# A change to a kernel

A Trainium2 kernel in raw Bass. Each change is traced through the code before it is run; then its result is given, and at the end why.

## The inputs

From the reference program:

~~~python
D_MODEL = 1024
BATCH = 1
SEQ = 1024
DEPTH = 2
GRID_W = 64
CTX_LEN = 256
EPS = 1e-6
NEG = -1e30
Q_BLOCK = 128
ROPE_DIM = 64
ROPE_THETA = 10000.0
A_HEADS = 8
A_KV_HEADS = 2
A_HEAD_DIM = ROPE_DIM
A_WINDOW = 128
B_HEADS = 4
B_HEAD_DIM = ROPE_DIM
C_HEADS = 4
C_Q_RANK = 256
C_KV_RANK = 128
C_NOPE_DIM = 128
C_ROPE_DIM = ROPE_DIM
C_V_DIM = 128
D_HEADS = 8
D_HEAD_DIM = 64
D_WIN_ROWS = 8
D_WIN_COLS = 16
MIX_EVEN = A_HEADS * A_HEAD_DIM + B_HEADS * 2 * B_HEAD_DIM
MIX_ODD = C_HEADS * C_V_DIM + D_HEADS * D_HEAD_DIM
EVEN_SPLITS = (A_HEADS * A_HEAD_DIM, A_KV_HEADS * A_HEAD_DIM, A_KV_HEADS * A_HEAD_DIM, B_HEADS * 2 * B_HEAD_DIM, B_HEADS * 2 * B_HEAD_DIM, B_HEADS * 2 * B_HEAD_DIM, MIX_EVEN)
ODD_SPLITS = (C_Q_RANK, C_KV_RANK, C_ROPE_DIM, D_HEADS * D_HEAD_DIM, D_HEADS * D_HEAD_DIM, D_HEADS * D_HEAD_DIM, MIX_ODD)
IN_EVEN = sum(EVEN_SPLITS)
IN_ODD = sum(ODD_SPLITS)
DEPTH_2 = 1
PLE_DIM = 256
HEAD_DIM = 64
ATTN_WIDTH = D_MODEL // 2
SSM_GROUP = 16
def setup_inputs(seed=0):
    out = dict(first_inputs(seed))
    for name, value in second_inputs(seed + 1).items():
        if name != "x":
            out[name + "_2"] = value
    return out
def setup_inputs(seed=0):
    import zlib
    import numpy as np
    out = dict(_drawn_inputs(seed))
    spreads = {}
    factors = {'ev_norm_g': 8.0,
     'ev_b_ada': 3.395,
     'ev_a_sink': 8.0,
     'ev_b_lambda': 8.0,
     'ev_b_subln_g': 8.0,
     'od_norm_g': 8.0,
     'od_b_ada': 4.978,
     'od_c_q_norm_g': 8.0,
     'od_c_kv_norm_g': 8.0,
     'od_d_rpb': 8.0,
     'final_norm_g': 3.056,
     'mix_norm_2': 8.0,
     'q_norm_2': 8.0,
     'k_norm_2': 8.0,
     'lambda_re_2': 64.0,
     'lambda_im_2': 55.016,
     'log_dt_2': 57.976,
     'b_re_2': 64.0,
     'b_im_2': 64.0,
     'c_re_2': 64.0,
     'c_im_2': 64.0,
     'b_glu_2': 40.836,
     'ple_norm_2': 64.0,
     'p_2': 2.893,
     'w_ple_gate_2': 4.329,
     'w_ple_proj_2': 2.895}
    for name, (base, spread) in spreads.items():
        noise = np.random.default_rng([zlib.crc32(name.encode()), seed]).standard_normal(out[name].shape)
        drawn = base * np.exp(spread * noise) if base else spread * noise
        out[name] = jnp.asarray(drawn.astype(out[name].dtype))
    for name, factor in factors.items():
        out[name] = (out[name] * factor).astype(out[name].dtype)
    return out
~~~

## The kernel

This version passes the check below. Parts that the changes do not touch are left out, as marked.

~~~python
import math
from contextlib import ExitStack
import numpy as np
import concourse.bass as bass
from concourse import mybir
F32 = mybir.dt.float32
ACT = mybir.ActivationFunctionType
ALU = mybir.AluOpType
AX_X = mybir.AxisListType.X
P = 128
D = 1024
KC = D // P
# ... lines 13 to 18 left out
HD = 64
# ... lines 20 to 26 left out
def shape_constants():
# ... lines 28 to 43 left out
    key = np.arange(P)[None]
# ... lines 45 to 61 left out
class Ring:
    def __init__(self, tensor, banks, full, drained):
        self.tensor, self.banks, self.full, self.drained = tensor, banks, full, drained
        self.side, self.count, self.total = [], [], {"act": 0, "dve": 0}
    def new(self, side):
        self.total[side] += 1
        self.side.append(side)
        self.count.append(self.total[side])
        return len(self.side) - 1
    def bank(self, f):
        return self.tensor[:, self.banks[f % len(self.banks)], :]
    def wait_free(self, eng, f):
        if f >= len(self.banks):
            self.wait_drained(eng, f - len(self.banks))
    def wait_full(self, eng, f):
        eng.wait_ge(self.full, f + 1)
    def wait_drained(self, eng, f):
        eng.wait_ge(self.drained[self.side[f]], self.count[f])
    def written(self, ins):
        ins.then_inc(self.full, 1)
    def consumed(self, ins, f):
        ins.then_inc(self.drained[self.side[f]], 1)
def build(nc, io, out):
    x, ctx_in = io["x"][0], io["ctx"][0]
    ctx = ExitStack()
    with ctx:
        def sb(name, n, dt=F32):
            return ctx.enter_context(nc.sbuf_tensor(name, [P, n], dt))
        def sem(name):
            return ctx.enter_context(nc.semaphore(name))
# ... lines 92 to 118 left out
        ident = sb("ident", P)
# ... lines 120 to 131 left out
            if len(shape) == 2:
                v = v.rearrange("p (a b) -> p a b", a=shape[0])
            return v
        psum = ctx.enter_context(nc.psum_tensor("psum", [P, 8, 512], F32))
# ... lines 136 to 141 stand in the diff
        s_first = sem("conditions_loaded")
        s_scale = sem("first_scales_ready")
        s_half = sem("first_input_weights_half_loaded")
        s_row_sums = sem("row_combinations_ready")
# ... lines 146 to 170 left out
        s_table = sem("bias_tables_step")
        s_tables = sem("bias_tables_ready")
        s_sink = sem("sink_columns_ready")
        s_pexp = sem("pair_probabilities_ready")
# ... lines 175 to 180 stand in the diff
        s_inverse = {kind: sem(f"{kind}_sums_inverted") for kind in ACROSS}
        s_inverses = {kind: sem(f"{kind}_inverses_stored") for kind in ACROSS}
        s_mix = sem("combined_probabilities_ready")
        s_pad = sem("rpb_padded")
# ... lines 185 to 245 left out
        sums = cols(4).rearrange("p (i l) -> p i l", i=2)
# ... lines 247 to 272 left out
        def plan_ada_chunk(a):
            j = len(a["w"]) + (0 if a["part"] == "cols" else 4)
            step = {"n": None, "fill": None, "turned": []}
            if len(a["w"]) < a["chunks"]:
                first = a["layer"] == 0 and a["part"] == "cols"
# ... lines 278 to 293 left out
        def plan_groups(tiles, gain, modulated, by_columns=False):
# ... lines 295 to 297 left out
                g = {"tiles": tiles[at:at + n], "first": xn_count[0] + at, "after": None, "gain": gain, "mod": modulated,
                     "j": 1 if tiles[at] >= NT else 0, "by_columns": by_columns, "fills": [None] * KC, "planned": 0, "side": None}
# ... lines 300 to 317 left out
            r = {"kind": "norm", "tiles": [{"t": t, "x": new_x(), "rq": new_rms(), "xn": xn_count[0] + i}
                                           for i, t in enumerate(tiles)], "groups": gs, "jobs": jobs}
# ... lines 320 to 324 left out
        def plan_proj(src, k, ncols, kind, tiles, dst, side="dve", turns=0, lhs=None, gain=None, y=None, turned_by=None,
                      back=False, hooks=None, jobs={}, needs={}):
            n = new_weights(src, k, ncols)
            r = {"kind": kind, "w": n, "dst": dst, "turns": turns, "lhs": lhs or "h", "gain": gain, "y": y, "tiles": [],
                 "back": back}
# ... lines 330 to 343 left out
                r["tiles"].append(j)
# ... lines 345 to 386 left out
        def plan_seven(kind, src, tiles, dst, plain, pieces, sums_at, first_at, y=None, gain=None, back=False, turned_by=None):
            n = new_weights(src, KC, 512)
            turns = 0 if kind == "copy" else 4
            side = "dve" if kind == "rope" else "act"
            r = {"kind": kind, "w": n, "dst": dst, "turns": turns, "lhs": "h", "gain": gain, "y": y, "tiles": [], "back": back,
                 "plain": [], "seven": [], "slab": new_slab(n, pieces), "first_at": first_at}
# ... lines 393 to 398 left out
            if kind == "gate":
                first = len(y_free)
# ... lines 401 to 406 left out
                r["tiles"].append(j)
# ... lines 408 to 418 left out
                r["tiles"] += [a, b]
            if kind == "gate":
                y_free[first:] = [(s_stage, j["st"] + 1) for j in r["tiles"]]
# ... lines 422 to 460 left out
        def plan_direct(src, k, blocks, ntok, dst, rhs="h"):
            n = new_weights(src, k, src.shape[2])
            r = {"kind": "direct", "w": n, "dst": dst, "rhs": rhs, "fills": []}
            for b, c0 in enumerate(blocks):
                for t0 in range(0, ntok, 512):
                    m = main.new("act" if len(r["fills"]) % 2 else "dve")
# ... lines 467 to 471 left out
        def plan_pairs(kind, pairs, scale, asides=()):
            todo = list(asides)
            for at, u in enumerate(pairs):
                u["at"], u["g"] = at, pair_count[0]
                pair_count[0] += 1
                if u["first"]:
# ... lines 478 to 481 left out
                if kind not in ACROSS:
# ... lines 483 to 492 left out
                if kind in ACROSS:
                    assert chunk_count[0] % 2 == 0
                    cuts = [0, len(tiles)] if len(tiles) <= 8 else [0, len(tiles) - 8, len(tiles)]
                n = len(cuts) - 1
                for c in range(n):
                    ch = {"ring": turn, "c": chunk_count[0], "tiles": tiles[cuts[c]:cuts[c + 1]], "end": chunk_count[0] + 1}
# ... lines 499 to 506 stand in the diff
                    if kind in HALVES and c >= 2:
                        ch["ring"] = main
                    elif kind in HALVES:
                        ch["f"] = turn.new("dve" if c else "act")
                    else:
                        ch["f"] = turn.new("act" if c % 2 or (n == 3 and c == 2) or kind == "diff" else "dve")
# ... lines 513 to 518 stand in the diff
            def ask(nxt, at, every):
                if todo and at % every == 2:
                    a = todo[0]
                    nxt["aside"] = (a, plan_ada_chunk(a))
                    if len(a["steps"]) == a["chunks"] + 1:
                        todo.pop(0)
            if kind == "diff":
# ... lines 526 to 528 left out
                def number_piece(at, c):
                    if at < len(pairs) and c < len(pairs[at]["pieces"]):
                        for lane in (1, 0):
                            pairs[at]["pieces"][c]["m"][lane] = main.new("dve")
# ... lines 533 to 542 left out
            number_scores(pairs[0])
            for at, u in enumerate(pairs):
                if at + 1 < len(pairs):
                    nxt = pairs[at + 1]
                    number_scores(nxt)
# ... lines 548 to 555 stand in the diff
                    if at >= 2 and kind not in ACROSS:
                        pairs[at - 2]["back"] = main.new("dve")
            if kind in HALVES and kind not in ACROSS:
                for u in pairs[-2:]:
                    u["back"] = main.new("dve")
            assert not todo
            return {"kind": kind, "pairs": pairs, "scale": scale, "asides": list(asides),
                    "inverses": main.new("act") if kind in ACROSS else None}
        def plan_out_pairs(w_out, tiles, yT, src, dst, kind, gain, modulated, schedule, pieces, sums_at):
            ws = [new_weights(kview(w_out[:, 512 * j:512 * j + 512]), KC, 512) for j in range(2)]
            gs = plan_groups(tiles, gain, modulated, kind == "gated")
            for g in gs[1:] if kind == "gated" else ():
                g["side"] = "act"
            r = {"kind": kind, "w": ws, "yT": yT, "src": src, "dst": dst, "tiles": [], "groups": gs, "gated_here": False,
                 "jobs": planned([(place, gs[g], n) for place, g, n in schedule]), "pairs_out": [],
                 "slabs": [new_slab(n, p) for n, p in zip(ws, pieces)]}
            for i, t in enumerate(tiles):
                r["tiles"].append({"t": t, "m": [None, None], "x": new_x(), "xn": xn_count[0] + i, "rq": None, "rq2": None, "at": i,
                                   "turned": None})
            def turn_later(i):
                r["tiles"][i]["turned"] = turn.new("act")
# ... lines 577 to 583 left out
                pair = {"at": p, "tiles": r["tiles"][2 * p:2 * p + 2], "quads": [None, None]}
                r["pairs_out"].append(pair)
                for name in ("rq", "rq2") if kind == "final" else ("rq",):
                    for j in pair["tiles"]:
# ... lines 588 to 593 left out
                        for i, j in enumerate(pair["tiles"]):
# ... lines 595 to 625 left out
            r["tiles"] = [{"t": t, "m": main.new("dve"), "hook": None, "jobs": jobs.get(t, []), "now": now.get(t, []),
                           "needs": {4: gs[1], 8: gs[2]}.get(t)} for t in tiles]
            for j in r["tiles"]:
# ... lines 629 to 631 left out
                    r["tiles"][i]["f"] = turn.new("act")
                    r["tiles"][i]["st"] = new_stage(r["tiles"][i]["f"])
                if j["t"] >= 4:
                    number_turns(j["jobs"])
            weights[n]["last"] = r["tiles"][-1]["m"]
# ... lines 637 to 653 left out
            return local + [{"at": at, "k0": S, "w": L, "add": None}], tiles
# ... lines 655 to 679 left out
        at = lambda home, *cs: [home[:, c:c + 1024] for c in cs]
        columns = [at(RQ, 10240, 11264, 12288, 13312), at(RQ, 14336, 15360) + at(RX, 0, 1024)]
# ... lines 682 to 725 left out
        columns = [[RQ[:, 9216 + 1024 * i:10240 + 1024 * i] for i in range(4)],
                   [RQ[:, 13312 + 1024 * i:14336 + 1024 * i] for i in range(3)] + [RP[:, 6144:7168]]]
# ... lines 728 to 750 left out
        at = lambda home, *cs: [home[:, c:c + 1024] for c in cs]
        columns = [at(RX, 0, 1024) + at(RQ, 12288, 13312), at(RQ, 14336, 8192, 9216, 11264)]
# ... lines 753 to 806 left out
        for _ in range(4):
            ssm["send"].append((main.new("dve"), main.new("dve")))
            plan_gate()
        for _ in range(4):
# ... lines 811 to 816 left out
        for _ in range(4):
# ... lines 818 to 833 left out
        ple = {"kind": "ple", "w": [], "tiles": [], "pairs_ple": [], "slabs": [], "order": []}
# ... lines 835 to 839 left out
        ple["tiles"] = [{"t": t, "x": new_x(), "fg": [None, None], "fp": [None, None], "jobs": [[], []]} for t in tokens]
        for p in range(4):
            pair = {"at": p, "tiles": ple["tiles"][2 * p:2 * p + 2], "quads": [None, None]}
# ... lines 843 to 847 left out
                    for i, j in enumerate(pair["tiles"]):
# ... lines 849 to 856 left out
                        pair["tiles"][i]["fp"][c] = main.new("dve")
# ... lines 858 to 862 left out
        for i, st in enumerate(stages):
# ... lines 864 to 871 left out
            if i < out_even["tiles"][0]["x"]:
# ... lines 873 to 891 left out
        def pair_slot(st, u, lane):
            kind = st["kind"]
            i = 2 * (u["at"] % (2 if kind == "latent" else 3)) + lane
            if kind in ("window", "grid"):
                return RP[:, 848 * i:848 * i + 848]
            return RP[:, 1280 * i:1280 * i + 1280] if i < 4 else RX[:, 1280 * (i - 4):1280 * (i - 3)]
# ... lines 898 to 910 left out
                    for j in s["tiles"]:
# ... lines 912 to 925 left out
        last_norm = all_stages[1]["tiles"][-1]["xn"]
        row_m = RM[:, 0:1024]
        bank_o = psum[:, 7, :]
        def pair_turned(c):
            return RP[:, 5120 + c % 4 * 512:5632 + c % 4 * 512]
        def turned_half(ch, half):
            at = 5120 + ch["c"] % 4 * 512
            v = RP[:, at:at + P * len(ch["tiles"])].rearrange("p (i q) -> p i q", q=P)
# ... lines 934 to 952 left out
            t0, n = g["tiles"][0] * P, len(g["tiles"]) * P
# ... lines 954 to 995 left out
        def _(sp):
# ... lines 997 to 1018 left out
            for n, (i, c) in enumerate(ple["order"]):
                j = ple["tiles"][i]
                half = slice(512 * c, 512 * c + 512)
                sp.wait_ge(s_ple, n + 1)
                sp.dma_start(out[0, j["t"] * P:(j["t"] + 1) * P, half], x_slot(j["x"])[:, half]).then_inc(s_final[i % 4], 16)
            for r in range(4):
                sp.wait_ge(s_final[r], 32 * len(range(r, len(ple["tiles"]), 4)))
        @block.gpsimd
        def _(gp):
# ... lines 1028 to 1033 left out
            def store_x(j, dst):
                s = j["x"] % 4
                gp.dma_start(dst, x_slot(j["x"])).then_inc(s_xs[s], 16)
                xs_stored[s] += 16
            def load_y_and_gate(j):
                i, t = j["at"], j["t"]
                rows = slice(t * P, (t + 1) * P)
                if i >= 3:
                    turn.wait_full(gp, out_mix["tiles"][i - 3]["turned"])
# ... lines 1043 to 1065 left out
            for si, st in enumerate(stages):
                k = st["kind"]
                if k == "norm":
                    for j in st["tiles"]:
# ... lines 1070 to 1078 left out
                    for i, name in enumerate(("c_re_2", "c_im_2")):
                        c4 = io[name][0].rearrange("(h r t) c n -> h t r c n", h=2, t=2)
                        for half in range(2):
                            for two in range(2):
                                gp.dma_start(c_ordered[i, half, :, :, two, :], c4[half, two]).then_inc(s_order, 16)
# ... lines 1084 to 1096 left out
                elif k in PAIRS:
# ... lines 1098 to 1101 left out
                        gp.wait_ge(s_xn, out_odd["tiles"][-1]["xn"] + 1)
# ... lines 1103 to 1107 left out
                    def table_step(ins):
                        tables[0] += 1
                        ins.then_inc(s_table, 1)
                        return tables[0]
                    def build_tables(hp):
# ... lines 1113 to 1115 left out
                        gp.wait_ge(s_table, table_step(gp.tensor_scalar(rpb_rows, rpb_rows, HD ** 0.5, None, ALU.mult)))
# ... lines 1117 to 1127 left out
                    def sink_columns(u):
                        if u["at"] >= 3:
                            ch = ps[u["at"] - 3]["turns"][-1]
                            ch["ring"].wait_full(gp, ch["f"])
# ... lines 1132 to 1134 left out
                        gp.tensor_scalar(slots[:, 2 * (u["at"] % 3):2 * (u["at"] % 3) + 2, u["w"]],
                                         sink[:, 2 * u["hp"]:2 * u["hp"] + 2], 1.0, None, ALU.mult).then_inc(s_sink, 1)
# ... lines 1137 to 1200 left out
                    for j in st["tiles"]:
# ... lines 1202 to 1226 left out
                    ts = st["tiles"]
# ... lines 1228 to 1242 left out
                elif k == "ssm":
# ... lines 1244 to 1258 left out
                    def attention_step(ins):
                        products[0] += 1
                        ins.then_inc(s_att_step, 1)
# ... lines 1262 to 1301 left out
                    load_y_and_gate(out_mix["tiles"][0])
                    gp.dma_start(p_nat, io["p_2"][0, 0].rearrange("(t p) c -> p t c", p=P)).then_inc(s_p, 16)
                    store_gate(st["gates"][12])
                    for j in out_mix["tiles"][1:3]:
# ... lines 1306 to 1310 left out
                    ts = st["tiles"]
                    for i, j in enumerate(ts):
                        if i < 4:
                            gp.wait_ge(s_xn, out_mix["tiles"][4 + i]["xn"] + 1)
# ... lines 1315 to 1318 left out
        def _(pe):
# ... lines 1320 to 1328 left out
            def turn_groups(jobs):
                for g, k in jobs:
                    if k == 0:
                        pe.wait_ge(s_xn, g["first"] + len(g["tiles"]))
                    f = g["fills"][k]
                    turn.wait_free(pe, f)
                    for i in range(len(g["tiles"])):
# ... lines 1336 to 1343 left out
            def settle(fills=pending):
                for ring, f in fills:
                    ring.wait_drained(pe, f)
# ... lines 1347 to 1472 left out
                for j in st["tiles"][:4]:
# ... lines 1474 to 1480 left out
                for j in st["tiles"]:
# ... lines 1482 to 1490 left out
                        turn_stage(st, st["tiles"][i])
# ... lines 1492 to 1500 left out
            for si, st in enumerate(stages):
# ... lines 1502 to 1509 left out
                    unturned = (st, st["tiles"][-1])
                    later += [(turn, j["f"]) for j in st["tiles"][-2:]] + [(main, st["tiles"][-1]["m"])]
                elif k in ("gated", "final", "plain"):
                    pending += later
                    later.clear()
                    ts = st["tiles"]
# ... lines 1516 to 1520 left out
                            last = pe.transpose(turn.bank(f)[:, b * P:(b + 1) * P], y_tile(j["at"])[:, P * b:P * b + P], ident[:, :])
# ... lines 1522 to 1533 left out
                    for pair in st.get("pairs_out", []):
                        if pair["at"] == (0 if k == "final" else 1):
                            settle()
                        for c in range(2):
                            if pair["at"]:
# ... lines 1539 to 1542 left out
                                if st["gated_here"] and c == 0:
                                    for j in pair["tiles"]:
                                        turn.wait_drained(pe, j["turned"])
# ... lines 1546 to 1552 left out
                                for i, j in enumerate(pair["tiles"]):
# ... lines 1554 to 1559 left out
                            for i, j in enumerate(pair["tiles"]):
                                f = j["m"][c]
                                if st["gated_here"]:
                                    if c == 0:
                                        turn.wait_drained(pe, j["turned"])
# ... lines 1565 to 1628 left out
                elif k in PROJ:
# ... lines 1630 to 1657 left out
                        pending.append((turn, st["tiles"][-3]["f"]))
                        continue
                    if "seven" in st:
# ... lines 1661 to 1679 left out
                        continue
# ... lines 1681 to 1686 left out
                        fs = [(main, st["tiles"][-1]["m"])]
# ... lines 1688 to 1691 left out
                elif k in PAIRS:
# ... lines 1693 to 1696 left out
                    def scores(u, pieces):
                        for i in range(len(u["qk"])):
                            for pc in pieces:
                                keys = slice(pc["k0"], pc["k0"] + pc["w"])
                                for lane in ((1, 0) if k == "diff" else (0, 1)):
                                    (q, kk), f = u["qk"][i][lane], pc["m"][lane]
                                    if i == 0:
                                        main.wait_free(pe, f)
                                    last = pe.matmul(main.bank(f)[:, 0:pc["w"]], q, kk[:, keys], start=i == 0,
# ... lines 1706 to 1718 stand in the diff
                                for half, f in enumerate(ch["halves"]):
                                    rows = slice(HD * half, HD * half + HD)
                                    last = pe.transpose(ring.bank(f)[:, HD * i:HD * i + HD], pair_slot(st, u, lane)[rows, at:at + P],
                                                        ident[rows, rows])
                                    if i == len(ch["tiles"]) - 1:
                                        ring.written(last)
                            return
                        ring.wait_free(pe, ch["f"])
                        for i, (lane, at, _) in enumerate(ch["tiles"]):
                            last = pe.transpose(ring.bank(ch["f"])[:, i * P:(i + 1) * P],
                                                pair_slot(st, u, lane)[:, at:at + P], ident[:, :])
                        ring.written(last)
                    def pair_values(u, chunks):
# ... lines 1732 to 1734 left out
                        for ch in u["turns"][chunks]:
                            for f in ch.get("halves", [ch["f"]]):
                                ch["ring"].wait_drained(pe, f)
                            for i, (lane, at, kt) in enumerate(ch["tiles"]):
                                p_t = pair_turned(ch["c"] + i // 4)[:, i % 4 * P:(i % 4 + 1) * P]
                                vc = u["vc"][lane]
                                first, final = at == 0, at == n_last * P
                                if k in HALVES:
                                    last = pe.matmul(bank_o[64 * lane:64 * lane + 64, 0:P], u["v"][:, kt, vc:vc + 64], p_t,
                                                     start=first, stop=final)
                                else:
                                    last = pe.matmul(bank_o[:, P * lane:P * lane + P], p_t, u["v"][:, kt, vc:vc + P],
                                                     start=first, stop=final)
                            last.then_inc(s_chunk, 2 if k in ACROSS else 1)
                    def turn_back(u):
                        pe.wait_ge(s_ot, u["g"] + 1)
                        main.wait_free(pe, u["back"])
                        main.written(pe.transpose(main.bank(u["back"])[:, 0:P], pair_out(u["g"]), ident[:, :]))
                    if k == "diff":
                        for u in ps[:2]:
                            scores(u, u["pieces"])
                        for i, u in enumerate(ps):
                            for ahead in ps[i + 2:i + 3]:
                                scores(ahead, ahead["pieces"])
                            for ch in u["turns"][:2]:
                                turn_chunk(u, ch)
                            if i:
                                pair_values(ps[i - 1], slice(None))
                            for ch in u["turns"][2:]:
                                turn_chunk(u, ch)
                            if u["aside"]:
                                modulation(*u["aside"])
                        pair_values(ps[-1], slice(None))
                        continue
# ... lines 1769 to 1771 left out
                    if k in HALVES:
                        for i, u in enumerate(ps):
                            for nxt in ps[i + 1:i + 2]:
                                scores(nxt, nxt["pieces"])
                            if i:
                                pair_values(ps[i - 1], slice(None))
# ... lines 1778 to 1785 stand in the diff
                            pair_values(ps[-1], slice(None))
                            pe.wait_ge(s_inverse[k], 1)
                            main.wait_free(pe, st["inverses"])
                            n = sums_of(st).shape[1]
                            main.written(pe.transpose(main.bank(st["inverses"])[0:n, 0:P], sums_of(st), ident[:, :]))
                            continue
                        turn_back(ps[-2])
                        pair_values(ps[-1], slice(None))
                        turn_back(ps[-1])
                        continue
                    for i, u in enumerate(ps):
# ... lines 1797 to 1800 left out
                        if before:
                            for ch in before["turns"][2:4]:
                                turn_chunk(before, ch)
                            if before["turns"][4:]:
                                pair_values(before, slice(0, 1))
                                turn_chunk(before, before["turns"][4])
                        if nxt and nxt["pieces"][2:]:
                            scores(nxt, nxt["pieces"][2:])
                        if before:
                            pair_values(before, slice(1 if before["turns"][4:] else 0, None))
                        if nxt and nxt["aside"]:
                            modulation(*nxt["aside"])
                        for ch in u["turns"][:2]:
                            turn_chunk(u, ch)
                    for ch in ps[-1]["turns"][2:4]:
                        turn_chunk(ps[-1], ch)
                    pair_values(ps[-1], slice(0, 1))
                    turn_chunk(ps[-1], ps[-1]["turns"][4])
                    pair_values(ps[-1], slice(1, None))
# ... lines 1820 to 1910 left out
                                for j in pair["tiles"][::-1]:
# ... lines 1912 to 1914 left out
                            for j in pair["tiles"]:
# ... lines 1916 to 2085 left out
        def _(dve):
            made, latest = {}, [None]
            def sig(ins, s, first=0):
                made[s.name] = made.get(s.name, first) + 1
                ins.then_inc(s, 1)
# ... lines 2091 to 2100 left out
            def drained(ring, ins, f):
                sig(ins, ring.drained["dve"])
# ... lines 2103 to 2143 left out
                    n = len(g["tiles"]) * P
# ... lines 2145 to 2152 left out
            def turned(st, j):
                turn.wait_full(dve, j["f"])
                dst = st["dst"]
# ... lines 2156 to 2321 left out
            def out_pairs(st, product):
# ... lines 2323 to 2334 left out
                    for j in pair["tiles"]:
# ... lines 2336 to 2338 left out
                def rows_combined(pair):
                    if plain:
                        dve.wait_ge(s_columns, 16)
                        for j in pair["tiles"]:
                            turn.wait_drained(dve, j["turned"])
                    combined_rows(pair["rows"])
                def rows_final(pair):
                    for j in pair["tiles"]:
# ... lines 2347 to 2447 left out
            for si, st in enumerate(stages):
# ... lines 2449 to 2475 left out
                elif k == "crossed":
# ... lines 2477 to 2482 left out
                    for b in (1, 3):
                        f = st["context"][b]
                        main.wait_full(dve, f)
                        drained(main, dve.tensor_copy(st["dst"][1][:, b, S:S + L], main.bank(f)[:, 0:L]), f)
# ... lines 2487 to 2548 left out
                elif k == "direct":
                    for e in st["fills"]:
                        if main.side[e["m"]] == "dve":
                            main.wait_full(dve, e["m"])
                            drained(main, dve.tensor_copy(st["dst"][:, e["b"], e["t0"]:e["t0"] + e["n"]],
# ... lines 2554 to 2573 left out
                elif k in PROJ:
                    if k == "latent_in":
                        dve.wait_ge(s_rope, 32)
                    for j in st["plain"] if "seven" in st else st["tiles"]:
# ... lines 2578 to 2596 left out
                        else:
# ... lines 2598 to 2608 left out
                            elif k == "kv_window":
# ... lines 2610 to 2614 left out
                                drained(main, dve.tensor_copy(st["dst"][1][:, t, :], bank[:, 128:256]), f)
# ... lines 2616 to 2643 left out
                    if "seven" in st:
                        to_turn = [unturned] if unturned is not None else carried
                        unturned = None
                        other = stages[si + 1] if "seven" in stages[si + 1] else None
# ... lines 2648 to 2663 left out
                    if k == "ssm_in":
                        first = stages[si + 1]
# ... lines 2666 to 2675 left out
                elif k in PAIRS:
# ... lines 2677 to 2686 left out
                    def minima(u, lane, c):
# ... lines 2688 to 2690 left out
                        if k == "grid" and u["first"] and c == 0:
                            dve.wait_ge(s_tables, u["hp"] + 1)
                        slots = 2 if k == "latent" else 3
                        if u["at"] >= slots and c == 0:
                            if k == "diff" and lane:
                                dve.wait_ge(s_mix, u["at"] - 2)
                            for ch in ps[u["at"] - slots]["turned"][lane]:
                                ch["ring"].wait_full(dve, ch["f"])
# ... lines 2699 to 2708 left out
                        main.wait_full(dve, f)
                        drained(main, dve.tensor_tensor_reduce(
                            pair_slot(st, u, lane)[:, pc["at"]:pc["at"] + pc["w"]], main.bank(f)[:, 0:pc["w"]], add,
                            -scale, start, ALU.add, ALU.min, mins[:, at, lane, c:c + 1]), f)
# ... lines 2713 to 2718 stand in the diff
                                if ch["c"] >= 4:
                                    dve.wait_ge(s_chunk, ch["c"] - 2)
                                src = ring.bank(f)[:, 0:HD * len(ch["tiles"])].rearrange("p (i q) -> p i q", q=HD)
                                drained(ring, dve.tensor_copy(turned_half(ch, 1), src), f)
                                continue
                            if ring.side[ch["f"]] != "dve":
                                continue
                            ring.wait_full(dve, ch["f"])
                            if ch["c"] >= 4:
                                dve.wait_ge(s_chunk, ch["c"] - 3)
                            n = len(ch["tiles"]) * P
                            drained(ring, dve.tensor_copy(pair_turned(ch["c"])[:, 0:n], ring.bank(ch["f"])[:, 0:n]), ch["f"])
                    def divide(u):
                        if k in ACROSS:
                            return
                        at = u["at"] % 2
                        dve.wait_ge(s_pexp, 2 * u["g"] + 2)
# ... lines 2736 to 2746 left out
                        p0, p1 = pair_slot(st, u, 0)[:, 0:u["w"]], pair_slot(st, u, 1)[:, 0:u["w"]]
                        sig(stt(p0, p1, mix[:, at:at + 1], p0, ALU.mult, ALU.add), s_mix)
                    def pair_y(u):
                        if k == "diff":
# ... lines 2751 to 2754 left out
                            ins = dve.tensor_tensor_reduce(temp[:, P * i:P * i + P], y, y, 1.0 / 128, 0.0, ALU.mult, ALU.add,
# ... lines 2756 to 2761 left out
                        if k == "latent":
                            dve.wait_ge(s_chunk, u["turns"][-1]["end"])
# ... lines 2764 to 2769 left out
                        r = recips[:, u["at"] % 3, :].unsqueeze(2).broadcast_to([P, 2, HD])
# ... lines 2771 to 2775 left out
                    if k == "diff":
# ... lines 2777 to 2789 left out
                        continue
# ... lines 2791 to 2793 left out
                    if k in HALVES:
                        for i, u in enumerate(ps):
                            for nxt in ps[i + 1:i + 2]:
                                for c in range(len(nxt["pieces"])):
                                    for lane in range(2):
                                        minima(nxt, lane, c)
# ... lines 2800 to 2806 stand in the diff
                            dve.wait_ge(s_pexp, 2 * ps[-1]["g"] + 2)
                            sig(dve.reciprocal(sums_of(st), sums_of(st)), s_inverse[k])
                            continue
                        for u in ps[-2:]:
                            pair_y(u)
                        continue
                    for i, u in enumerate(ps):
# ... lines 2814 to 2817 left out
                        if before:
                            turned_chunks(before, before["turns"][2:4])
# ... lines 2820 to 2824 left out
                        if before:
                            turned_chunks(before, before["turns"][4:])
# ... lines 2827 to 2831 left out
                        turned_chunks(u, u["turns"][:2])
                        if before and not (nxt and nxt["aside"]):
                            pair_y(before)
                    turned_chunks(ps[-1], ps[-1]["turns"][2:])
# ... lines 2836 to 2880 left out
        def _(act):
            steps = [0]
            def step(ins):
                steps[0] += 1
                ins.then_inc(s_act, 1)
# ... lines 2886 to 2912 left out
            def turned(st, j):
                k, dst, t, f = st["kind"], st["dst"], j["t"], j["f"]
# ... lines 2915 to 2996 left out
            for si, st in enumerate(stages):
# ... lines 2998 to 3002 left out
                if k == "norm":
                    for j in st["tiles"][:4]:
                        norm_tile(j)
                    for half in range(2):
                        act.wait_ge(s_scale, half + 1)
# ... lines 3008 to 3023 left out
                elif k in ("gated", "final", "plain"):
# ... lines 3025 to 3043 left out
                    def out_rows(pair):
                        for name in ("rq", "rq2") if k == "final" else ("rq",):
                            for j in pair["tiles"]:
                                first = k == "final" and name == "rq"
                                counts[first] += 1
                                act.wait_ge(s_sq2 if first else s_res, counts[first])
# ... lines 3050 to 3093 left out
                elif k in PROJ:
# ... lines 3095 to 3101 left out
                    for j in st["plain"] if "seven" in st else st["tiles"]:
# ... lines 3103 to 3127 left out
                        if unturned is not None and turn.side[unturned[1]["f"]] == "act":
                            turned(*unturned)
                        unturned = (st, j) if st["turns"] else None
                        normed_groups(j["jobs"])
                    if "seven" in st:
# ... lines 3133 to 3138 left out
                        if "seven" not in stages[si + 1] and stages[si + 1]["kind"] != "across":
                            for x in carried:
                                if turn.side[x[1]["f"]] == "act":
                                    turned(*x)
                            carried = []
                    if unturned is not None and stages[si + 1]["kind"] not in PROJ:
                        if turn.side[unturned[1]["f"]] == "act":
                            turned(*unturned)
                        unturned = None
                elif k in PAIRS:
                    ps = st["pairs"]
                    def exponential(u, lane):
# ... lines 3151 to 3156 left out
                        pr = pair_slot(st, u, lane)[:, 0:w]
                        n = len(u["pieces"])
                        total = sums[:, at, lane:lane + 1]
                        if k in ACROSS:
                            col = (2 * u["hp"] + lane) * (NTC if k == "window" else NT) + u["t"]
                            total = sums_of(st)[:, col:col + 1]
                        fn(pr, pr, ACT.Exp, bias=mins[:, at, lane, n - 1:n], scale=-1.0, accum_out=total).then_inc(s_pexp, 1)
# ... lines 3164 to 3169 stand in the diff
                                if ch["c"] >= 4:
                                    act.wait_ge(s_chunk, ch["c"] - 2)
                                src = ring.bank(f)[:, 0:HD * len(ch["tiles"])].rearrange("p (i q) -> p i q", q=HD)
                                ring.consumed(fn(turned_half(ch, 0), src, ACT.Copy), f)
                                continue
                            if ring.side[ch["f"]] != "act":
                                continue
                            ring.wait_full(act, ch["f"])
                            if ch["c"] >= 4:
                                act.wait_ge(s_chunk, ch["c"] - 3)
                            n = len(ch["tiles"]) * P
                            ring.consumed(fn(pair_turned(ch["c"])[:, 0:n], ring.bank(ch["f"])[:, 0:n], ACT.Copy), ch["f"])
                    def pair_outputs(u):
                        if k == "latent":
                            return
                        act.wait_ge(s_chunk, u["turns"][-1]["end"])
                        if k == "diff" or k in ACROSS:
                            if u["first"] and u["block"] >= 2:
                                act.wait_ge(s_ystore[u["block"] % 2], 16 * (u["block"] // 2))
                        if k in ACROSS:
                            fn(pair_block(st, u["block"])[:, u["y"]:u["y"] + P], bank_o[:, 0:P], ACT.Copy).then_inc(s_ot, 1)
                            return
                        if k == "diff":
                            fn(pair_block(st, u["block"])[:, u["y"]:u["y"] + P], bank_o[:, 0:P], ACT.Copy,
# ... lines 3194 to 3197 left out
                        fn(pair_out(u["g"]), bank_o[:, 0:P], ACT.Copy).then_inc(s_ot, 1)
                    if k == "diff":
                        for lane in (1, 0):
                            exponential(ps[0], lane)
                        for i, u in enumerate(ps):
# ... lines 3203 to 3205 left out
                            turned_chunks(u, u["turns"][:2])
                            if i:
                                pair_outputs(ps[i - 1])
                            turned_chunks(u, u["turns"][2:])
# ... lines 3210 to 3213 left out
                        continue
                    for lane in range(2):
                        exponential(ps[0], lane)
                    if k in HALVES:
                        for i, u in enumerate(ps):
                            for nxt in ps[i + 1:i + 2]:
# ... lines 3220 to 3226 stand in the diff
                        if k in ACROSS:
                            f = st["inverses"]
                            n = sums_of(st).shape[1]
                            main.wait_full(act, f)
                            main.consumed(fn(inverse_rows(st), main.bank(f)[0:n, 0:P], ACT.Copy), f)
                        continue
                    for i, u in enumerate(ps):
                        before = ps[i - 1] if i else None
                        nxt = ps[i + 1] if i + 1 < len(ps) else None
                        if before:
                            turned_chunks(before, before["turns"][2:4])
                        if nxt:
                            exponential(nxt, 0)
                        if before:
                            turned_chunks(before, before["turns"][4:])
                            pair_outputs(before)
                        turned_chunks(u, u["turns"][:2])
                        if nxt:
                            exponential(nxt, 1)
                    turned_chunks(ps[-1], ps[-1]["turns"][2:])
# ... lines 3247 to 3255 left out
                elif k == "ssm":
                    for q, f in enumerate(st["ut"]):
                        turn.wait_full(act, f)
                        turn.consumed(fn(uT[:, 4 * q:4 * q + 4, :], turn.bank(f).rearrange("p (g m) -> p g m", g=4), ACT.Copy), f)
# ... lines 3260 to 3317 left out
~~~

## The check

Each version is built for the chip and then run in the instruction-level simulator with its race detector on. The run must end, and the outputs must be finite and agree with the reference within bounds. A version can fail by a data race, a semaphore race, a deadlock, NaN or inf, wrong values, a read of memory that it has not written, or a refusal by the build. The simulator fills memory that was never written with NaN and refuses most reads of bytes that still belong to an earlier tile.

## Change 1, to the kernel above

~~~diff
--- before.py
+++ after.py
@@ -136,6 +136,7 @@
         HALVES = ("window", "grid", "dilated")
         ACROSS = ('window', 'grid', 'dilated')
         divided = [0]
+        woven_count = [0]
         main = Ring(psum, [0, 1, 2, 3, 4], sem("main_full"), {"act": sem("main_read_act"), "dve": sem("main_read_dve")})
         turn = Ring(psum, [5, 6], sem("turn_full"), {"act": sem("turn_read_act"), "dve": sem("turn_read_dve")})
         early = Ring(psum, [7], sem("first_modulation_full"), {"dve": sem("first_modulation_read")})
@@ -175,6 +176,7 @@
         s_chunk = sem("pair_values_chunk_summed")
         s_ot = sem("pair_outputs_copied")
         s_rec = sem("pair_reciprocals_ready")
+        s_woven = sem("excess_first_halves_turned")
         s_gated = sem("columns_gated")
         s_scaled = sem("columns_scaled")
         s_rload = [sem(f"inverses{i}_loaded") for i in range(2)]
@@ -499,8 +501,13 @@
                     if kind in ACROSS:
                         ch["ring"], ch["end"] = main if c < n - 1 else turn, chunk_count[0] + 2
                         if c == n - 1:
-                            ch["halves"] = [turn.new("act"), turn.new("dve")]
-                            ch["f"] = ch["halves"][1]
+                            woven = n == 2 and len(tiles) <= 12
+                            if woven:
+                                second, first = turn.new("dve"), turn.new("act")
+                                ch["halves"], ch["f"] = [first, second], first
+                            else:
+                                ch["halves"] = [turn.new("act"), turn.new("dve")]
+                                ch["f"] = ch["halves"][1]
                         u["turns"].append(ch)
                         chunk_count[0] += 2
                         continue
@@ -513,6 +520,9 @@
                     u["turns"].append(ch)
                     chunk_count[0] += 1
                 u["turned"] = [[ch for ch in u["turns"] if any(x[0] == lane for x in ch["tiles"])][-1:] for lane in range(2)]
+                if kind in ACROSS and woven:
+                    woven_count[0] += 1
+                    u["woven"], u["turned"] = woven_count[0], [u["turns"]] * 2
             def number_scores(u):
                 for pc in u["pieces"]:
                     pc["m"] = [main.new("dve") for _ in range(2)]
@@ -548,8 +558,11 @@
                     ask(nxt, at, 4 if kind in HALVES else 6)
                 if kind in ACROSS:
                     for ch in u["turns"][:-1]:
-                        ch["halves"] = [main.new("act"), main.new("dve")]
-                        ch["f"] = ch["halves"][1]
+                        if len(ch["tiles"]) <= 4:
+                            ch["f"] = main.new("dve" if at % 2 else "act")
+                        else:
+                            ch["halves"] = [main.new("act"), main.new("dve")]
+                            ch["f"] = ch["halves"][1]
                 elif kind in HALVES:
                     for c, ch in enumerate(u["turns"][2:]):
                         ch["f"] = main.new("dve" if c else "act")
@@ -1706,13 +1719,43 @@
                                                      stop=i == len(u["qk"]) - 1)
                                     if i == len(u["qk"]) - 1:
                                         main.written(last)
+                    def turn_woven(u):
+                        rest, eight = u["turns"]
+                        pe.wait_ge(s_pexp, 2 * u["g"] + 2)
+                        for ch in (rest, eight):
+                            for f in ch.get("halves", [ch["f"]]):
+                                ch["ring"].wait_free(pe, f)
+                        r = len(rest["tiles"])
+                        first, second = eight["halves"]
+                        whole = main.bank(rest["f"])
+                        def turn_half(at, half, dst):
+                            lane, key, _ = (rest["tiles"] + eight["tiles"])[at]
+                            rows = slice(HD * half, HD * half + HD)
+                            return pe.transpose(dst, pair_slot(st, u, lane)[rows, key:key + P], ident[rows, rows])
+                        for at in range(r + 8):
+                            if at < r:
+                                ins = turn_half(at, 0, whole[:, P * at:P * at + HD])
+                                if at == r - 1:
+                                    ins.then_inc(s_woven, 1)
+                            else:
+                                last = turn_half(at, 0, turn.bank(first)[:, HD * (at - r):HD * (at - r) + HD])
+                            if at < 8:
+                                other = turn_half(r + at, 1, turn.bank(second)[:, HD * at:HD * at + HD])
+                            else:
+                                if at == 8:
+                                    pe.wait_ge(s_woven, u["woven"])
+                                other = turn_half(at - 8, 1, whole[:, P * (at - 8) + HD:P * (at - 8) + P])
+                            if at == 7:
+                                turn.written(other)
+                        turn.written(last)
+                        main.written(other)
                     def turn_chunk(u, ch):
                         if k == "diff":
                             pe.wait_ge(s_mix, u["at"] + 1)
                         else:
                             pe.wait_ge(s_pexp, 2 * u["g"] + 1 + max(x[0] for x in ch["tiles"]))
                         ring = ch["ring"]
-                        if k in ACROSS:
+                        if "halves" in ch:
                             for f in ch["halves"]:
                                 ring.wait_free(pe, f)
                             for i, (lane, at, _) in enumerate(ch["tiles"]):
@@ -1778,8 +1821,11 @@
                             for nxt in ps[i + 1:i + 2]:
                                 if nxt["aside"]:
                                     modulation(*nxt["aside"])
-                            for ch in u["turns"]:
-                                turn_chunk(u, ch)
+                            if "woven" in u:
+                                turn_woven(u)
+                            else:
+                                for ch in u["turns"]:
+                                    turn_chunk(u, ch)
                             if i >= 2 and k not in ACROSS:
                                 turn_back(ps[i - 2])
                         if k in ACROSS:
@@ -2713,6 +2759,14 @@
                     def turned_chunks(u, chunks):
                         for ch in chunks:
                             ring = ch["ring"]
+                            if k in ACROSS and "halves" not in ch:
+                                if ring.side[ch["f"]] == "dve":
+                                    ring.wait_full(dve, ch["f"])
+                                    if ch["c"] >= 4:
+                                        dve.wait_ge(s_chunk, ch["c"] - 2)
+                                    n = len(ch["tiles"]) * P
+                                    drained(ring, dve.tensor_copy(pair_turned(ch["c"])[:, 0:n], ring.bank(ch["f"])[:, 0:n]), ch["f"])
+                                continue
                             if k in ACROSS:
                                 f = ch["halves"][1]
                                 ring.wait_full(dve, f)
@@ -2800,7 +2854,7 @@
                                 if nxt["aside"]:
                                     modulation(*nxt["aside"])
                             divide(u)
-                            turned_chunks(u, u["turns"])
+                            turned_chunks(u, u["turns"][::-1])
                             if i >= 2 and k not in ACROSS:
                                 pair_y(ps[i - 2])
                         if k in ACROSS:
@@ -3164,6 +3218,14 @@
                     def turned_chunks(u, chunks):
                         for ch in chunks:
                             ring = ch["ring"]
+                            if k in ACROSS and "halves" not in ch:
+                                if ring.side[ch["f"]] == "act":
+                                    ring.wait_full(act, ch["f"])
+                                    if ch["c"] >= 4:
+                                        act.wait_ge(s_chunk, ch["c"] - 2)
+                                    n = len(ch["tiles"]) * P
+                                    ring.consumed(fn(pair_turned(ch["c"])[:, 0:n], ring.bank(ch["f"])[:, 0:n], ACT.Copy), ch["f"])
+                                continue
                             if k in ACROSS:
                                 f = ch["halves"][0]
                                 ring.wait_full(act, f)
@@ -3220,7 +3282,7 @@
                                 exponential(nxt, 0)
                             if i:
                                 pair_outputs(ps[i - 1])
-                            turned_chunks(u, u["turns"])
+                            turned_chunks(u, u["turns"][::-1])
                             for nxt in ps[i + 1:i + 2]:
                                 exponential(nxt, 1)
                         pair_outputs(ps[-1])
~~~

### Trace

1. Hunks in order.
 - `woven_count` and `s_woven`: a Python counter and one new semaphore.
 - Planning of the last chunk: a woven unit (`n == 2`, at most 12 tiles) takes its `turn` fills as `second` (dve) then `first` (act), with `ch["f"] = first`.
 - `u["woven"]` is numbered and `u["turned"]` becomes both chunks for both lanes.
 - The rest chunk with at most 4 tiles takes one `main` fill, act or dve by `at % 2`.
 - `turn_woven` on PE: transposes alternate between two row halves, over three banks.
 - `turn_chunk` branches on `"halves" in ch`; the PE loop picks `turn_woven`.
 - DVE and ACT `turned_chunks` gain a whole-bank copy for a single-fill rest, and chunks are taken in reversed order.

2. Do the two planning conditions agree? `n == 2` means more than 8 tiles, cut as `[0, len-8, len]`. So eight has 8 tiles and rest has r = len-8. `len(tiles) <= 12` is r ≤ 4, the same as `len(ch["tiles"]) <= 4`. With 13 to 16 tiles both sides keep halves. With n = 1, `woven` is False and `turns[:-1]` is empty. `woven` is always set at c = n-1 before `if kind in ACROSS and woven`; other kinds short-circuit. They agree.

3. Fill order on `turn`. Say second = f, first = f+1. `wait_full` needs the semaphore at f+1 for second and f+2 for first. PE signals `turn.written(other)` at `at == 7`, when `other` is the eighth second-half transpose, and `turn.written(last)` after the loop. So the first increment means second and the next means first. Sides match the consumers: ACT takes `halves[0]` = first ("act"), DVE takes `halves[1]` = second ("dve"). `wait_free` asks for f-1 and f-2, the previous unit's pair, drained before its values were multiplied. Closed by the numbering.

4. Loop by hand, r = 2 (10 tiles).
 - at = 0: half 0 of tile 0 to `whole[0:64]`, half 1 of tile 2 to `second[0:64]`.
 - at = 1: half 0 of tile 1 to `whole[128:192]` with `s_woven` +1; half 1 of tile 3 to second.
 - at = 2: half 0 of tile 2 to `first[0:64]`. at = 7: half 1 of tile 9 to `second[448:512]`.
 - at = 8: wait on `s_woven`, then half 1 of tile 0 to `whole[64:128]`. at = 9: tile 9 to `first[448:512]`, tile 1 half 1 to `whole[192:256]`.
 Every half of every tile is written once. For r = 4, at = 8 to 11 fills `whole` half 1 for tiles 0 to 3, ending at column 512, one bank. Complete.

5. Do two row tiles meet in one bank? The Trainium skill's PSUM page warns that different row tiles may not write one bank at the same time, and that software must order them. Rows 0-63 write whole, then first; rows 64-127 write second, then whole. The only shared bank is whole. The second tenant waits `pe.wait_ge(s_woven, u["woven"])`, and the increment sits on the transpose at r-1, the last half-0 write there. An increment attached to an engine instruction fires at its completion. First and second each see one row half. The wait closes it.

6. Can a later bit clear damage `whole`? A starting write clears written bits over the bank, not data, and these transposes write rather than accumulate, at disjoint columns. Data of the first halves stays.

7. Can a reader meet PE in a bank? DVE reads second after `at == 7`; PE then writes first and whole only. ACT reads first after `last`; only the final `other`, into whole, remains. `main.written(other)` is on the last write to whole, and matmuls complete in program order on PE by the skill's TensorE page, so half 0 is also done. No conflict.

8. Is `s_woven` counted right? One increment per woven unit, one wait in that same unit, both on PE. Unit numbers rise with planning, beside `u["g"]`, which already serves waits such as `s_pexp >= 2 * u["g"] + 2`. The increment precedes its wait in the stream (r-1 ≤ 3 < 8), so the wait is always met, and only by its own unit's increment.

9. Numbering on `main`. Planned: scores of nxt, its aside, then the rest fill. PE: `scores(nxt)`, values of the previous unit, modulation, `turn_woven`. DVE: minima of nxt, modulation, `turned_chunks`. A rest of an odd unit is drained by DVE in that place; of an even one by ACT. `wait_drained` uses the side recorded at `new`, so the counts follow.

10. Does the reversal break the reuse of `pair_turned`? Let rest.c = 8, eight.c = 10. Eight uses slots 2 and 3 and waits `s_chunk >= 8`; rest uses slot 0 and waits `s_chunk >= 6`. Each chunk adds 2, so 8 means chunks up to 6 are summed, including the old holder 6. PE issues `pair_values(ps[i - 1])` before turning u, so the count comes. The rest copy writes at most 512 columns, where `pair_turned(ch["c"] + i // 4)` reads for i < 4. The old and new writers may be different engines: PE waited for the old drains before the sum that is waited on. Ordered.

11. Could the reversal deadlock? ACT waits for first, which needs the whole weave to be issued. The weave waits up front for three free banks and `s_pexp`. ACT gave `exponential(u, 1)` in the previous iteration; the previous `turn` drains are behind it; the `main` bank five fills back belongs to scores of nxt, an aside or earlier work. DVE drains nxt's minima before `turned_chunks`. ACT's `exponential(nxt, 0)` depends on those minima, from scores issued before the weave. For 13 to 16 tiles PE turns rest into main, then eight into turn; eight never waits on rest's drain, so reading eight first is safe. No cycle.

12. Reuse of pair slots. DVE's `minima` three units later waits both chunks' `f`: rest on main (the last transpose of the weave) and first on turn. That covers every read of the slot. A shorter wait is in gpsimd's `sink_columns`: `ps[u["at"] - 3]["turns"][-1]`, now first, signalled one transpose before the end. Can it overwrite bytes still read?

13. The transpose outstanding reads rest tile r-1, in rows 64-127. Tiles run lane by lane if the list follows the lane sums, so r = 2 means 5 tiles a lane and keys below 256; r = 4 means 6 tiles and keys below 512. The sink column is at the new unit's `u["w"]`. With L = CTX_LEN = 256 always in the key list (`local + [... "w": L ...]`), w is at least 256, and with 128-wide neighbours 512 or 640 for the window. Column 256 or above lies outside keys below 256. The window's own piece lines are left out, so a 6-tile window cannot be excluded by print alone; its edge units would still be about 512 or more. Lines after the wait are left out too. Likely disjoint.

14. Consumers. `pair_values` waits `ch.get("halves", [ch["f"]])`, so a single-fill rest is covered, and eight waits on both halves. Operands are legal: 64-row transposes with `ident[rows, rows]` are the form already used, PSUM reads go to ACT and DVE only, and SBUF does not grow. One more semaphore stands against the 256 on the core, of which some are reserved; the printed names are fewer, though the full list is left out.

15. Weighing. The riskiest access is the late second-half write into `whole`, closed by `pe.wait_ge(s_woven, u["woven"])`. The residual doubt is the earlier release of sink columns, which appears to touch other columns. No printed line leads to a failure, so the forecast is that it runs clean.

Verdict before the run: it passes the check (chance of passing: 86 in 100).

### Result

The version passed the check. It also gave the right result on a Trainium2 chip.

## Why change 1 passed

A near version failed with a data race:

~~~text
PsumBankConflict: PSUM bank conflict (core 0): PE WRITE(psum) and the earlier PE WRITE(psum) both use PSUM bank 2, partitions 0-31, and nothing orders them: the earlier instruction is PE instruction #481 and engine PE is only synchronized with PE instructions through #466. PSUM collision: two Tensor Engine matmuls from different row tiles (stationary operands at SBUF partitions 0 and 64, tiling mode 64x128) write the same PSUM bank quadrant (partitions 0-127 and 0-127) without ordering. The PE array runs different row tiles of one tiling mode concurrently; on trn2 this is NRT error 1004 (PSUM_COLLISION) at 4 or more fp32 columns per matmul and silently wrong sums at 1-2 columns.
[cut]
~~~

From that version to this one (the hunks that bear on the fault; 2 others are left out):

~~~diff
--- before.py
+++ after.py
@@ -137,4 +137,5 @@
         ACROSS = ('window', 'grid', 'dilated')
         divided = [0]
+        woven_count = [0]
         main = Ring(psum, [0, 1, 2, 3, 4], sem("main_full"), {"act": sem("main_read_act"), "dve": sem("main_read_dve")})
         turn = Ring(psum, [5, 6], sem("turn_full"), {"act": sem("turn_read_act"), "dve": sem("turn_read_dve")})
@@ -176,4 +177,5 @@
         s_ot = sem("pair_outputs_copied")
         s_rec = sem("pair_reciprocals_ready")
+        s_woven = sem("excess_first_halves_turned")
         s_gated = sem("columns_gated")
         s_scaled = sem("columns_scaled")
@@ -515,4 +521,7 @@
                     chunk_count[0] += 1
                 u["turned"] = [[ch for ch in u["turns"] if any(x[0] == lane for x in ch["tiles"])][-1:] for lane in range(2)]
+                if kind in ACROSS and woven:
+                    woven_count[0] += 1
+                    u["woven"], u["turned"] = woven_count[0], [u["turns"]] * 2
             def number_scores(u):
                 for pc in u["pieces"]:
@@ -1726,5 +1735,7 @@
                         for at in range(r + 8):
                             if at < r:
-                                turn_half(at, 0, whole[:, P * at:P * at + HD])
+                                ins = turn_half(at, 0, whole[:, P * at:P * at + HD])
+                                if at == r - 1:
+                                    ins.then_inc(s_woven, 1)
                             else:
                                 last = turn_half(at, 0, turn.bank(first)[:, HD * (at - r):HD * (at - r) + HD])
@@ -1732,4 +1743,6 @@
                                 other = turn_half(r + at, 1, turn.bank(second)[:, HD * at:HD * at + HD])
                             else:
+                                if at == 8:
+                                    pe.wait_ge(s_woven, u["woven"])
                                 other = turn_half(at - 8, 1, whole[:, P * (at - 8) + HD:P * (at - 8) + P])
                             if at == 7:
~~~

The place most easily broken is the bank `whole`, which the weave writes from two row tiles: first halves from rows 0-63, later second halves from rows 64-127 at `whole[:, P * (at - 8) + HD:P * (at - 8) + P]`. The PSUM skill page says that different row tiles may not write one bank at the same time and that software must order them.

Two lines do so. At `at == r - 1` the last first-half transpose carries `ins.then_inc(s_woven, 1)`; at `at == 8` PE runs `pe.wait_ge(s_woven, u["woven"])` before the first second-half write into `whole`. The banks for `first` and `second` each receive one row half only, so they need no such wait.

The near version lacked both lines. Its message names two PE writes to PSUM bank 2, with stationary operands at partitions 0 and 64, and PE synchronized only through #466 while the earlier write is #481. Bank 2 belongs to `main`, so the pair is very likely a first-half and a second-half write into `whole`. The rule comes from the message and the skill page. The near diff also widens `u["turned"]`, so that DVE's wait before reusing a slot covers the rest chunk; the near run stopped at the bank conflict, so it does not show what the old value would have done.

The trace in hindsight. The forecast was right. Step 5 decided it, asking whether two row tiles meet in one bank and closing on the `s_woven` pair; step 8 showed that the wait is always met. Recounted: r = 4 ends at column 512, `at == 8` always comes after r-1 ≤ 3, and fill f+1 needs the semaphore at f+2. Step 6 stated without a quoted line that transposes do not accumulate; the PSUM page says that of 1- and 2-byte elements, while this tensor is F32, and the disjoint columns carry the point only with data kept. Steps 12 and 13 rested on left-out lines for `sink_columns`; the pass settles that doubt for the simulator's run. Step 9 also leaned on unseen lines.

To carry over. When transposes from different row halves are interleaved on PE, list the row tiles writing each PSUM bank, and where two share one, look for a semaphore wait that covers the last write of the first, directly or through its reader, or an explicit drain; PE issue order alone does not separate them.
